# A change to a kernel

A Trainium2 kernel in raw Bass. Each change is traced through the code before it is run; then its result is given, and at the end why.

## The inputs

From the reference program:

~~~python
D_MODEL = 1024
BATCH = 1
SEQ = 256
DEPTH = 1
D_MIX = D_MODEL
HEAD_DIM = 64
MLSTM_HEADS = (D_MIX // 2) // HEAD_DIM
MOBA_HEADS = (D_MIX // 2) // HEAD_DIM
MLSTM_WIDTH = MLSTM_HEADS * HEAD_DIM
MOBA_WIDTH = MOBA_HEADS * HEAD_DIM
MLSTM_CHUNK = 128
CONV_WIDTH = 4
MOBA_BLOCK = 256
MOBA_TOPK = 3
MOBA_Q_CHUNK = 64
N_EXPERTS = 32
TOP_K = 4
D_FF = D_MODEL
SWIGLU_LIMIT = 7.0
SWIGLU_ALPHA = 1.702
PLE_DIM = 256
RMS_EPS = 1e-6
PROJ_COLS = 4 * MLSTM_WIDTH + 2 * MLSTM_HEADS + 3 * MOBA_WIDTH
kernel_name = "hymba_mlstm_moba_moe_block"
_drawn_inputs = setup_inputs
def setup_inputs(seed: int = 0) -> dict:
    key = jax.random.key(seed)
    ks = jax.random.split(key, 24)
    L = DEPTH
    def nrm(k, shape, scale):
        return jax.random.normal(k, shape, jnp.float32) * scale
    return {
        "x": nrm(ks[0], (BATCH, SEQ, D_MODEL), 1.0),
        "p": nrm(ks[1], (DEPTH, BATCH, SEQ, PLE_DIM), 1.0),
        "mix_norm_g": 1.0 + nrm(ks[2], (L, D_MODEL), 0.02),
        "w_in": nrm(ks[3], (L, D_MODEL, PROJ_COLS), D_MODEL ** -0.5),
        "conv_w": nrm(ks[4], (L, CONV_WIDTH, 2 * MLSTM_WIDTH), CONV_WIDTH ** -0.5),
        "conv_b": nrm(ks[5], (L, 2 * MLSTM_WIDTH), 0.02),
        "igate_b": nrm(ks[6], (L, MLSTM_HEADS), 0.1),
        "fgate_b": jnp.linspace(3.0, 6.0, MLSTM_HEADS, dtype=jnp.float32) + nrm(ks[7], (L, MLSTM_HEADS), 0.1),
        "mlstm_head_g": 1.0 + nrm(ks[8], (L, MLSTM_HEADS, HEAD_DIM), 0.02),
        "q_norm_g": 1.0 + nrm(ks[9], (L, HEAD_DIM), 0.02),
        "k_norm_g": 1.0 + nrm(ks[10], (L, HEAD_DIM), 0.02),
        "w_out": nrm(ks[11], (L, D_MIX, D_MODEL), D_MIX ** -0.5),
        "ffn_norm_g": 1.0 + nrm(ks[12], (L, D_MODEL), 0.02),
        "w_router": nrm(ks[13], (L, D_MODEL, N_EXPERTS), D_MODEL ** -0.5),
        "b_router": nrm(ks[14], (L, N_EXPERTS), 0.01),
        "w_gate_up": nrm(ks[15], (L, N_EXPERTS, D_MODEL, 2 * D_FF), D_MODEL ** -0.5),
        "b_gate_up": nrm(ks[16], (L, N_EXPERTS, 2 * D_FF), 0.02),
        "w_down": nrm(ks[17], (L, N_EXPERTS, D_FF, D_MODEL), D_FF ** -0.5),
        "b_down": nrm(ks[18], (L, N_EXPERTS, D_MODEL), 0.02),
        "ple_norm_g": 1.0 + nrm(ks[19], (L, D_MODEL), 0.02),
        "w_ple_gate": nrm(ks[20], (L, D_MODEL, D_MODEL), D_MODEL ** -0.5),
        "w_ple_proj": nrm(ks[21], (L, PLE_DIM, D_MODEL), PLE_DIM ** -0.5),
    }
def setup_inputs(seed=0):
    import zlib
    import numpy as np
    out = dict(_drawn_inputs(seed))
    spreads = {}
    factors = {'igate_b': 64.0,
     'q_norm_g': 4.822,
     'b_gate_up': 5.928,
     'b_down': 6.833,
     'ple_norm_g': 46.166}
    for name, (base, spread) in spreads.items():
        noise = np.random.default_rng([zlib.crc32(name.encode()), seed]).standard_normal(out[name].shape)
        drawn = base * np.exp(spread * noise) if base else spread * noise
        out[name] = __import__('jax').numpy.asarray(drawn.astype(out[name].dtype))
    for name, factor in factors.items():
        out[name] = (out[name] * factor).astype(out[name].dtype)
    return out
~~~

## The kernel

This version passes the check below. Parts that the changes do not touch are left out, as marked.

~~~python
from contextlib import ExitStack
import concourse.bass as bass
from concourse import mybir
F32 = mybir.dt.float32
I32 = mybir.dt.int32
U32 = mybir.dt.uint32
ALU = mybir.AluOpType
ACT = mybir.ActivationFunctionType
AX = mybir.AxisListType
P = 128
EPS = 1e-6
LIMIT = 7.0
ALPHA = 1.702
TOP_K = 4
MASKED = -1.0e30
RING = 6
SLOTS = 64
def hybrid_layer(nc, x, p, mix_norm_g, w_in, conv_w, conv_b, igate_b, fgate_b, mlstm_head_g, q_norm_g,
                 k_norm_g, w_out, ffn_norm_g, w_router, b_router, w_gate_up, b_gate_up, w_down, b_down,
                 ple_norm_g, w_ple_gate, w_ple_proj, out):
    S, D = x.shape[1:]
    H, DH = mlstm_head_g.shape[1:]
    E = w_router.shape[2]
    PLE = p.shape[3]
    K = D // P
    TT = S // P
    W = H * DH
    CONV = conv_w.shape[1]
    PAIRS = E // 2
    NB = 512
    HALVES = D // NB
    IG = 4 * W
    MB = IG + 2 * H
    SECTIONS = [MB, MB + W, MB + 2 * W, 0, W, 2 * W, 3 * W]
    CHUNK_QK, CHUNK_WO_B, CHUNK_PLE, CHUNK_WO_A = 3, 7, 8, 9
    J_NORM, J_VB, J_QK, J_V, J_O, J_WO_B, J_PLE, J_WO_A = 0, 4, 6, 14, 16, 18, 22, 26
    JOB_CHUNK = [0, 0, 1, 1, 2, 2, 3, 3, 3, 3, 4, 4, 4, 4, 5, 5, 6, 6] + [7] * 4 + [8] * 4 + [9] * 8
    JOBS = len(JOB_CHUNK)
    MOE0 = 10
    LATE = 16 * 10
    GATE_STEPS = 10
    POST = 7
    CONSTS = 16
    PER_PAIR = K + K // 2
    TRI = P + S
    ROWS = 10
    QUADS = TT * HALVES
# ... lines 48 to 50 left out
    with ctx:
        def sb(name, shape, dt=F32):
            return ctx.enter_context(nc.sbuf_tensor(name, shape, dt))
        def sem(name):
            return ctx.enter_context(nc.semaphore(name))
        hu = ctx.enter_context(nc.psum_tensor("hu", [P, 4, NB], F32))
        po = ctx.enter_context(nc.psum_tensor("po", [P, 2, NB], F32))
        aux = ctx.enter_context(nc.psum_tensor("aux", [P, 2, NB], F32))
        ring = sb("ring", [P, RING, 4096])
        ident = sb("ident", [P, P])
        tri = sb("tri", [P, P])
        before = sb("before", [P, P])
# ... lines 63 to 76 left out
        bias = sb("bias", [P, 2, NB])
        xt = sb("xt", [P, TT, D])
# ... lines 79 to 109 left out
        VX = TT * H * (DH + 1)
# ... lines 111 to 122 left out
        sel = dmat[:, 0, 0:P]
        onehot, ghot = (expo[:].rearrange("p a b -> p (a b)")[:, i * S:(i + 1) * S]
                        .rearrange("p (t e s) -> p t e s", t=TT, e=2) for i in range(2))
        ghotT = expo[:].rearrange("p a b -> p (a b)")[:, 2 * S:3 * S]
# ... lines 127 to 139 left out
        out_s = mixT[:].rearrange("p k s -> p (k s)")[:, D:2 * D]
# ... lines 141 to 149 left out
        chunk_done = sem("chunk_done")
# ... lines 151 to 220 left out
        y_done = sem("y_done")
        sel_ready = sem("sel_ready")
        onehot_ready = sem("onehot_ready")
        ghot_ready = sem("ghot_ready")
        ghotT_ps = sem("ghotT_ps")
        ghotT_ready = sem("ghotT_ready")
        xg_ps = sem("xg_ps")
        xg_ready = sem("xg_ready")
# ... lines 229 to 235 left out
        out_s_ready = sem("out_s_ready")
        scatter_ps = sem("scatter_ps")
# ... lines 238 to 250 left out
        def slot(n, width, parts):
            return ring[:, n % RING, 0:parts * width].rearrange("p (k n) -> p k n", n=width)
        def wait_chunk(eng, n):
            eng.wait_ge(ring_full[n % RING], 16 * (n // RING + 1))
        def last_of_chunk(j):
            return j + 1 == JOBS or JOB_CHUNK[j + 1] != JOB_CHUNK[j]
        def done_job(j, ins):
            ins.then_inc(chunk_done if last_of_chunk(j) else job_ps, 1)
        def wait_job(eng, j):
            if last_of_chunk(j):
                eng.wait_ge(chunk_done, JOB_CHUNK[j] + 1)
            else:
                eng.wait_ge(job_ps, sum(not last_of_chunk(i) for i in range(j + 1)))
        QUAD_BANKS = [hu[:, 2, :], hu[:, 3, :], po[:, 0, :], po[:, 1, :]]
        def quad(buf, q):
            return buf[:, q // HALVES, (q % HALVES) * NB:(q % HALVES + 1) * NB]
        block = ctx.enter_context(nc.Block())
        @block.sync
        def _(sp):
            for tt in range(TT):
                sp.dma_start(xt[:, tt, :], x_src[:, tt, :]).then_inc(x_loaded[tt], 16)
            def load(n, dst, src):
                if n >= RING:
                    sp.wait_ge(chunk_done, n - RING + 1)
                sp.dma_start(dst, src).then_inc(ring_full[n % RING], 16)
            sp.wait_ge(zero_ready, 1)
# ... lines 277 to 299 left out
            for j in range(4):
                sp.dma_start(bias[32 * j:32 * j + E, 0, :], b_gate_up[0][:, j * NB:(j + 1) * NB]).then_inc(late_loaded, 16)
            for j in range(HALVES):
                sp.dma_start(bias[32 * j:32 * j + E, 1, :], b_down[0][:, j * NB:(j + 1) * NB]).then_inc(late_loaded, 16)
            load(CHUNK_PLE, slot(CHUNK_PLE, D, PLE // P), w_pp_k)
            load(CHUNK_WO_A, slot(CHUNK_WO_A, D, 4), w_out_k[:, 0:4, :])
            def load_pair(it, pair):
                for c in range(PER_PAIR):
                    s = (MOE0 + c) % RING
                    sp.wait_ge(chunk_done, it * PER_PAIR + (MOE0 + c - RING + 1))
                    if c < K:
                        sp.dma_start(ring[:, s, :].rearrange("p (e n) -> p e n", e=2),
                                     gu_src[c, :, bass.ds(pair * 2, 2), :]).then_inc(ring_full[s], 16)
                    else:
                        j = c - K
                        sp.dma_start(ring[:, s, :].rearrange("p (e n) -> p e n", e=2),
                                     dn_src[j, :, bass.ds(pair * 2, 2), :]).then_inc(ring_full[s], 16)
# ... lines 317 to 324 left out
            for c in range(2):
                s = (MOE0 + c) % RING
                sp.wait_ge(chunk_done, npass * (PER_PAIR * PAIRS) + (MOE0 + c - RING + 1))
                sp.dma_start(slot(MOE0 + c, D, 4), w_pg_k[:, 4 * c:4 * c + 4, :]).then_inc(ring_full[s], 16)
            for q in range(QUADS):
                sp.wait_ge(fin_step, 2 * q + 2)
                sp.dma_start(quad(out_dst, q), quad(xs, q)).then_inc(stored, 16)
            sp.wait_ge(stored, 16 * TT * HALVES)
        @block.gpsimd
        def _(pool):
            g = nc.gpsimd
            g.memset(rows, 0.0).then_inc(zero_ready, 1)
            g.memset(w_if, 0.0).then_inc(zero_ready, 1)
            g.memset(ident[:], 0.0).then_inc(zero_ready, 1)
            g.memset(sel_gate[:], 0.0).then_inc(zero_ready, 1)
            pool.wait_ge(zero_ready, 4)
# ... lines 341 to 374 left out
            def mask_decay(h):
                pool.wait_ge(dmat_ready, h + 1)
                d = dmat[:, h % 2, :].rearrange("p (b s) -> p b s", b=3)[:, 0:3:2, :]
                g.tensor_tensor(d, d, tri[:].rearrange("p (o s) -> p o s", o=1).to_broadcast([P, 2, P]),
                                ALU.mult).then_inc(dmask_ready, 1)
            def head_squares(grp):
                pool.wait_ge(post_step, POST * grp + 4)
                c = grp * S
                g.tensor_tensor(hm[:, :, W + c:W + c + S], hm[:, :, c:c + S], hm[:, :, c:c + S], ALU.mult)\
                 .then_inc(post_sq, 1)
# ... lines 385 to 387 left out
            for tt in range(TT):
                pool.wait_ge(og_ready, tt + 1)
                g.tensor_tensor(og[:, tt, :], og[:, tt, :], g_head[:], ALU.mult).then_inc(ogg_ready, 1)
            for h in range(4, 7):
                mask_decay(h)
            head_squares(0)
            mask_decay(7)
            head_squares(1)
            pool.wait_ge(wr_loaded, 16)
            pool.wait_ge(cols_ready, 1)
            g.tensor_tensor(w_r[:], w_r[:], cols[:, :, 9:10].to_broadcast([P, K, E]), ALU.mult).then_inc(wr_ready, 1)
            pool.wait_ge(x2_ready, 12)
            g.memset(sel_expert[:], 0.0).then_inc(zero_ready, 1)
            pool.wait_ge(zero_ready, 10)
            for j in range(4):
                v = sel_expert[32 * j:32 * j + 32]
                g.affine_select(out=v, in_=v, compare_op=ALU.not_equal, fill=1.0, base=0,
                                pattern=[[-1, E], [0, SLOTS]], channel_multiplier=1).then_inc(sel_built, 1)
        @block.tensor
        def _(pe):
            mm = nc.tensor.matmul
            tr = nc.tensor.transpose
            def evacuated(j):
                if j < J_VB:
                    pe.wait_ge(normed_ready, j - J_NORM + 1)
# ... lines 413 to 424 left out
                else:
                    pe.wait_ge(x2_ready, QUADS + j - J_WO_A + 1)
            def job(j):
                n = JOB_CHUNK[j]
# ... lines 429 to 487 left out
            def norm_transposes(i):
                pe.wait_ge(normed_ready, i + 1)
                if i >= 2:
                    pe.wait_ge(bqT_ready, i - 1)
                elif i == 0:
                    pe.wait_ge(gate_step, GATE_STEPS)
                for j in range(4):
                    last = tr(aux[:, i % 2, j * P:(j + 1) * P], normed[:, i % 2, j * P:(j + 1) * P], ident[:])
                last.then_inc(normT_ps, 1)
# ... lines 497 to 505 left out
            def head_rows(h):
                return slice(DH * (h % 2), DH * (h % 2) + DH)
            def moba_scores(h):
                if h == 0:
                    pe.wait_ge(bqT_ready, 4)
                if h >= 2:
                    pe.wait_ge(bias_ready, h - 1)
                r = head_rows(h)
                q, k = bqT[r, h // 2, :], bqT[r, 4 + h // 2, :]
                mm(po[:, h % 2, 0:P], q[:, 0:P], k[:, 0:P], start=True, stop=True)
                mm(po[:, h % 2, P:TRI], q[:, P:S], k, start=True, stop=True).then_inc(bscore_ps, 1)
            def moba_transposes(h):
                pe.wait_ge(pn_ready, 2 * h + 2)
                if h == 0:
                    pe.wait_ge(acol_ready, 1)
                    pe.wait_ge(emc_ready, 1)
                if h >= 2:
                    pe.wait_ge(pnT_ready, h - 1)
                for b in range(3):
                    last = tr((aux[:, 0, :] if h % 2 else hu[:, 2, :])[:, b * P:(b + 1) * P],
                              smat[:, h % 2, b * P:(b + 1) * P], ident[:])
                last.then_inc(pnT_ps, 1)
            def moba_values(h):
                pe.wait_ge(pnT_ready, h + 1)
                if h == 0:
                    pe.wait_ge(vb_ready, TT)
                if h % 2 == 0 and h >= 4:
                    pe.wait_ge(bo_ready, h // 2 - 1)
                r = head_rows(h)
                v = vb[:, :, h * DH:(h + 1) * DH]
                bank = aux[:, 1, :] if h // 2 % 2 else hu[:, 3, :]
                mm(bank[r, 0:S], v[:, 0, :], dmat[:, h % 2, 0:S], start=True, stop=False)
                mm(bank[r, P:S], v[:, 1, :], dmat[:, h % 2, S:TRI], start=False, stop=True).then_inc(bo_ps, 1)
            moba_scores(0)
            moba_scores(1)
# ... lines 541 to 547 left out
            def mlstm_scores(h):
                pe.wait_ge(qk_ready, K)
                if h == 0:
                    pe.wait_ge(const_ready, CONSTS)
                    pe.wait_ge(pnT_ready, H)
                if h >= 2:
                    pe.wait_ge(smat_ready, h - 1)
                mm((aux[:, 0, :] if h % 2 else hu[:, 2, :])[:, 0:S], sel_head[:, h, :], negm[:], start=True, stop=True)
                r = head_rows(h)
                q, k = qkT[r, h // 2, :], qkT[r, 4 + h // 2, :]
                mm(po[:, h % 2, 0:S], k[:, 0:P], q, start=True, stop=True)
                mm(po[:, h % 2, S:TRI], k[:, P:S], q[:, P:S], start=True, stop=True).then_inc(mscore_ps, 1)
            def mlstm_num(h):
                pe.wait_ge(smat_ready, h + 1)
# ... lines 562 to 570 left out
                mm(bank[:, n:2 * n], s[:, P:S], vx[:, 0, h, :], start=True, stop=False)
                mm(bank[:, n:2 * n], s[:, S:TRI], vx[:, 1, h, :], start=False, stop=True).then_inc(num_ps, 1)
            def output_transposes(grp):
                pe.wait_ge(hm_ready, grp + 1)
                bank = aux[:, 0, :] if grp else hu[:, 2, :]
                for j in range(2):
                    for tt in range(TT):
                        c = grp * S + j * P
                        last = tr(bank[:, j * S + tt * P:j * S + (tt + 1) * P], hm[:, tt, c:c + P], ident[:])
                last.then_inc(hmT_ps, 1)
# ... lines 581 to 610 left out
            def quad_transposes(q):
                for j in range(4):
                    last = tr(QUAD_BANKS[q][:, j * P:(j + 1) * P], quad(xt, q)[:, j * P:(j + 1) * P], ident[:])
                last.then_inc(xq_ps, 1)
            def logits(tt):
                pe.wait_ge(xq_ready, HALVES * (tt + 1))
                for k in range(K):
                    last = mm(aux[:, tt, 0:E], hT[:, k, tt * P:(tt + 1) * P], w_r[:, k, :], start=(k == 0), stop=(k == K - 1))
                last.then_inc(logit_ps, 1)
            job(J_WO_A + 4)
            job(J_WO_A + 5)
            for q in range(2):
                pe.wait_ge(x2_ready, 2 * QUADS + q + 1)
                quad_transposes(q)
            job(J_WO_A + 6)
# ... lines 626 to 628 left out
            for q in range(2, 4):
                pe.wait_ge(x2_ready, 2 * QUADS + q + 1)
                quad_transposes(q)
            logits(1)
            pe.wait_ge(mask_ready, 1)
            mm(hu[:, 0, 0:E], before[:], mask[:, 0, :], start=True, stop=True)
            pe.wait_ge(mask_ready, 2)
            mm(hu[:, 0, E:2 * E], ones[:], mask[:, 0, :], start=True, stop=False)
            mm(hu[:, 0, E:2 * E], before[:], mask[:, 1, :], start=False, stop=True)
            mm(hu[:, 0, 2 * E:3 * E], ones[:], mask[:, 0, :], start=True, stop=False)
            mm(hu[:, 0, 2 * E:3 * E], ones[:], mask[:, 1, :], start=False, stop=True).then_inc(pos_ps, 1)
            def gather():
                for k in range(K):
                    for tt in range(TT):
                        last = mm(aux[:, k // 4, (k % 4) * P:(k % 4 + 1) * P], h2[:, tt, k * P:(k + 1) * P],
                                  onehot[:, tt, :, :].rearrange("p e s -> p (e s)"), start=(tt == 0), stop=(tt == TT - 1))
                last.then_inc(xg_ps, 1)
            pe.wait_ge(onehot_ready, 1)
            pe.wait_ge(xs_ready, 2 * TT)
            gather()
            pe.wait_ge(npass_ready, 1)
            npass = pe.value_load(npass_i[0:1, 0:1], min_val=1, max_val=S // SLOTS)
            with pe.Fori(0, npass) as ps:
                with pe.Fori(0, PAIRS) as pair:
                    it = ps * PAIRS + pair
                    pe.wait_ge(ghot_ready, it + 1)
                    pe.wait_ge(xg_ready, it * 2 + 2)
                    for tt in range(TT):
                        last = tr(aux[:, 0, tt * P:(tt + 1) * P], ghot[:, tt, :, :].rearrange("p e s -> p (e s)"), ident[:])
                    last.then_inc(ghotT_ps, 1)
                    pe.wait_ge(sel_ready, it + 1)
                    for j in range(4):
                        mm(hu[:, j, :], sel[32 * j:32 * j + E, :], bias[32 * j:32 * j + E, 0, :], start=True, stop=False, skip_group_check=True)
                    for k in range(K):
                        s = (MOE0 + k) % RING
                        pe.wait_ge(ring_full[s], it * 32 + 16 * ((MOE0 + k) // RING + 1))
                        for j in range(4):
                            for e in range(2):
                                last = mm(hu[e * SLOTS:(e + 1) * SLOTS, j, :], xg[:, k, e * SLOTS:(e + 1) * SLOTS],
                                          ring[:, s, e * 2048 + j * NB:e * 2048 + (j + 1) * NB],
                                          start=False, stop=(k == K - 1), skip_group_check=True)
                        last.then_inc(chunk_done, 1)
                    pe.wait_ge(onehot_ready, it + 2)
                    pe.wait_ge(ghotT_ready, it + 1)
                    gather()
                    pe.wait_ge(xg_ready, it * 2 + 4)
                    for c in range(2):
                        pe.wait_ge(act_ready, it * 2 + (c + 1))
                        for b in range(4):
                            c0 = (2 * c + b // 2) * 2 * P + b % 2
                            last = tr(aux[:, c, b * P:(b + 1) * P], act_s[:, c0:c0 - b % 2 + 2 * P:2], ident[:])
                        last.then_inc(actT_ps, 1)
                    for n in range(HALVES):
                        mm(po[:, n, :], sel[32 * n:32 * n + E, :], bias[32 * n:32 * n + E, 1, :], start=True, stop=False,
                           skip_group_check=True)
                    for j in range(K // 2):
                        c = K + j
                        s = (MOE0 + c) % RING
                        if j % 2 == 0:
                            pe.wait_ge(actT_ready, it * 2 + (j // 2 + 1))
                        pe.wait_ge(ring_full[s], it * 32 + 16 * ((MOE0 + c) // RING + 1))
                        for f in range(2):
                            for n in range(HALVES):
                                for e in range(2):
                                    o = (e * 2 + f) * D + n * NB
                                    last = mm(po[e * SLOTS:(e + 1) * SLOTS, n, :],
                                              actT[:, 2 * j + f, e * SLOTS:(e + 1) * SLOTS], ring[:, s, o:o + NB],
                                              start=False, stop=(j == K // 2 - 1 and f == 1),
                                              skip_group_check=True)
                        last.then_inc(chunk_done, 1)
                    for n in range(HALVES):
                        pe.wait_ge(out_s_ready, it * 2 + (n + 1))
                        for tt in range(TT):
                            last = mm(hu[:, tt * 2 + n, :], ghotT[:, tt * P:(tt + 1) * P], out_s[:, n * NB:(n + 1) * NB],
                                      start=True, stop=True)
                    last.then_inc(scatter_ps, 1)
                    pe.wait_ge(y_done, it * QUADS + QUADS)
            for q in range(QUADS):
                quad_transposes(q)
            for tt in range(TT):
                pe.wait_ge(hT_act, 8 + 4 * tt)
                pe.wait_ge(hT_dve, 8 + 4 * tt)
                for n in range(HALVES):
                    for k in range(K):
                        if tt == 0 and n == 0 and k % 4 == 0:
                            c = k // 4
                            pe.wait_ge(ring_full[(MOE0 + c) % RING], npass * (PAIRS * 32) + 16 * ((MOE0 + c) // RING + 1))
                        last = mm(hu[:, (tt * 2 + n) % 2, :] if tt == 0 else aux[:, n, :], hT[:, k, tt * P:(tt + 1) * P],
                                  slot(MOE0 + k // 4, D, 4)[:, k % 4, n * NB:(n + 1) * NB],
                                  start=(k == 0), stop=(k == K - 1))
                    last.then_inc(fin_ps, 1)
        @block.vector
        def _(dve):
            v = nc.vector
            def rstd(i):
                dve.wait_ge(root_ready, i + 1)
                v.reciprocal(stat[:, 16 + i:17 + i], stat[:, 8 + i:9 + i]).then_inc(rstd_ready, 1)
                dve.wait_ge(rstd_ready, i + 1)
                return stat[:, 16 + i:17 + i]
            for tt in range(TT):
                r = rstd(tt)
                v.tensor_scalar(xs[:, tt, :], xt[:, tt, :], r, None, ALU.mult).then_inc(xs_ready, 1)
            dve.wait_ge(cols_ps, 1)
            v.tensor_copy(cols[:].rearrange("p k r -> p (k r)"), aux[:, 0, 0:K * ROWS]).then_inc(cols_ready, 1)
            dve.wait_ge(cols_ready, 1)
            for k in range(4, K):
# ... lines 735 to 737 left out
            dve.wait_ge(gpart_ps, 1)
            v.tensor_copy(gpart, aux[:, 1, 0:S]).then_inc(gpart_ready, 1)
            def normed_half(i):
                ss = small[:, 0:H]
                dve.wait_ge(sq_ready, i + 1)
                v.tensor_reduce(ss, xs[:, i % 2, 0:W].rearrange("p (h d) -> p h d", h=H), AX.X, ALU.add).then_inc(nstat, 1)
                dve.wait_ge(nroot, i + 1)
                v.reciprocal(small[:, 3 * H:4 * H], small[:, 2 * H:3 * H]).then_inc(nstat, 1)
# ... lines 746 to 752 left out
            def normed_transposed(i):
                dve.wait_ge(normT_ps, i + 1)
                j, tt = 4 * (i // 2), i % 2
                v.tensor_scalar(bqT[:, j:j + 4, tt * P:(tt + 1) * P],
                                aux[:, i % 2, :].rearrange("p (j t) -> p j t", j=4),
                                cols[:, 0, 7 + i // 2:8 + i // 2], DH ** -0.5 if i < 2 else 1.0,
                                ALU.mult, ALU.mult).then_inc(bqT_ready, 1)
# ... lines 760 to 763 left out
            def gate(ins):
                n[0] += 1
                ins.then_inc(gate_step, 1)
                dve.wait_ge(gate_step, n[0])
# ... lines 768 to 788 left out
            def moba_max(h):
                dve.wait_ge(bscore_ps, h + 1)
                slope = 2.0 ** (-8.0 * (h + 1) / H)
                b = expo[:, h % 2, :]
                v.scalar_tensor_tensor(out=b, in0=dist[:], scalar=slope, in1=po[:, h % 2, 0:TRI],
                                       op0=ALU.mult, op1=ALU.add).then_inc(bias_ready, 1)
                dve.wait_ge(bias_ready, h + 1)
                v.tensor_reduce(negmax[:, h % 2, 0:1], b[:, 0:P], AX.X, ALU.max, negate=True).then_inc(bmax_ready, 1)
                v.tensor_reduce(negmax[:, h % 2, 1:2], b[:, P:TRI], AX.X, ALU.max, negate=True).then_inc(bmax_ready, 1)
# ... lines 798 to 800 left out
            for h in range(H):
# ... lines 802 to 812 left out
                for back in range(1, CONV):
                    dve.wait_ge(conv_step, CONV * h + back)
                    v.scalar_tensor_tensor(out=qkT[:, h, back:S], in0=src[:, 0:S - back],
                                           scalar=cols[:, h, 5 - back:6 - back], in1=qkT[:, h, back:S],
                                           op0=ALU.mult, op1=ALU.add).then_inc(conv_step, 1)
                if h + 2 < H:
                    moba_max(h + 2)
            def residual(j):
                wait_job(dve, j)
                i = j - J_WO_B if j < J_PLE else QUADS + j - J_WO_A
                if i >= QUADS:
                    dve.wait_ge(x2_ready, i - QUADS + 1)
                x_q = quad(xt, i % QUADS)
                v.tensor_tensor(x_q, x_q, hu[:, j % 2, :], ALU.add).then_inc(x2_ready, 1)
            post = [0]
            def step(ins):
                post[0] += 1
                ins.then_inc(post_step, 1)
                dve.wait_ge(post_step, post[0])
            def mlstm_output(grp):
                heads = slice(4 * grp, 4 * grp + 4)
                def st(c):
                    return small[:, 64 + 8 * c:72 + 8 * c].rearrange("p (t h) -> p t h", t=TT)
                def wide(c):
                    return st(c).rearrange("p t (h o) -> p t h o", o=1).to_broadcast([P, TT, 4, DH])
# ... lines 838 to 856 left out
            def routed(ins, wait=True):
                steps[0] += 1
                ins.then_inc(route, 1)
                if wait:
                    dve.wait_ge(route, steps[0])
            def route_tile(tt):
                dve.wait_ge(ss_ready, TT + HALVES * (tt + 1))
                c = 24 + 2 * tt
                v.tensor_tensor(stat[:, 2 + tt:3 + tt], stat[:, c:c + 1], stat[:, c + 1:c + 2], ALU.add).then_inc(sum_ready, 1)
                r = rstd(TT + tt)
                dve.wait_ge(late_loaded, LATE)
# ... lines 868 to 873 left out
                routed(v.tensor_tensor(eq[:, tt, :, :],
                                       iota_e[:].rearrange("p (e o) -> p e o", o=1).to_broadcast([P, E, TOP_K]),
                                       topf[:, tt, 0:TOP_K].rearrange("p (o k) -> p o k", o=1).to_broadcast([P, E, TOP_K]),
                                       ALU.is_equal))
                v.tensor_reduce(mask[:, tt, :], eq[:, tt, :, :], AX.X, ALU.add).then_inc(mask_ready, 1)
                v.tensor_scalar(stat[:, 32 + tt:33 + tt], top[:, tt, 0:1], -1.0, None, ALU.mult).then_inc(negtop_ready, 1)
                v.scalar_tensor_tensor(out=xs[:, tt, :], in0=xt[:, tt, :], scalar=r, in1=g_ffn[:],
                                       op0=ALU.mult, op1=ALU.mult).then_inc(xs_ready, 1)
            for h in range(H):
# ... lines 883 to 889 left out
                if h >= 2:
                    dve.wait_ge(num_ps, h - 1)
                v.scalar_tensor_tensor(out=smat[:, h % 2, :], in0=po[:, h % 2, 0:TRI], scalar=DH ** -0.5,
                                       in1=dmat[:, h % 2, :], op0=ALU.mult, op1=ALU.mult).then_inc(smat_ready, 1)
                if h >= 4:
# ... lines 895 to 898 left out
            dve.wait_ge(wr_loaded, 16)
            for j in range(2 * QUADS):
                residual(J_WO_A + j)
                if j == QUADS + 1 or j == 2 * QUADS - 1:
                    route_tile(j // 2 % 2)
            dve.wait_ge(pos_ps, 1)
            routed(v.scalar_tensor_tensor(out=posm[:, :, 0:E], in0=hu[:, 0, 0:TT * E].rearrange("p (t e) -> p t e", t=TT),
                                          scalar=1.0, in1=mask[:], op0=ALU.add, op1=ALU.mult))
            routed(v.tensor_scalar(posm[:, :, E:E + 2], posm[:, :, 0:2], -float(SLOTS), None, ALU.add))
            routed(v.tensor_reduce(cnt[:, 0:1], hu[:, 0, 2 * E:3 * E], AX.X, ALU.max), False)
            def one_hot(first):
                v.tensor_tensor(onehot, iota_s[:].rearrange("p (a b s) -> p a b s", a=1, b=1).to_broadcast([P, TT, 2, SLOTS]),
                                posm[:, :, first].rearrange("p t (e o) -> p t e o", o=1).to_broadcast([P, TT, 2, SLOTS]),
                                ALU.is_equal).then_inc(onehot_ready, 1)
            one_hot(slice(0, 2))
            dve.wait_ge(route, steps[0])
            for j in range(1, S // SLOTS):
                routed(v.tensor_scalar(cnt[:, j:j + 1], cnt[:, 0:1], float(j * SLOTS), None, ALU.is_gt), j == 3)
            routed(v.tensor_reduce(cnt[:, 4:5], cnt[:, 1:4], AX.X, ALU.add))
            v.tensor_scalar(npass_i[:], cnt[0:1, 4:5], 1.0, None, ALU.add).then_inc(npass_ready, 1)
            dve.wait_ge(route_exp, TT)
            routed(v.tensor_tensor(gates[:], gates[:], mask[:], ALU.mult))
            routed(v.tensor_reduce(stat[:, 34:36], gates[:], AX.X, ALU.add))
            routed(v.reciprocal(stat[:, 36:38], stat[:, 34:36]))
            for tt in range(TT):
                v.tensor_scalar(gates[:, tt, :], gates[:, tt, :], stat[:, 36 + tt:37 + tt], None, ALU.mult)\
                 .then_inc(gates_ready, 1)
            dve.wait_ge(gates_ready, TT)
            def add_y():
                for q in range(QUADS):
                    v.tensor_tensor(quad(xt, q), quad(xt, q), hu[:, q, :], ALU.add).then_inc(y_done, 1)
            dve.wait_ge(sel_built, 4)
            dve.wait_ge(npass_ready, 1)
            npass = dve.value_load(npass_i[0:1, 0:1], min_val=1, max_val=S // SLOTS)
            with dve.Fori(0, npass) as ps:
                with dve.Fori(0, PAIRS) as pair:
                    it = ps * PAIRS + pair
                    v.tensor_copy(sel.rearrange("p (e s) -> p e s", e=2), sel_expert[:, bass.ds(pair * 2, 2), :])\
                     .then_inc(sel_ready, 1)
                    dve.wait_ge(onehot_ready, it + 1)
                    gp = gates[:, :, bass.ds(pair * 2, 2)]
                    v.tensor_tensor(ghot, onehot, gp.rearrange("p t (e o) -> p t e o", o=1)
                                    .to_broadcast([P, TT, 2, SLOTS]), ALU.mult).then_inc(ghot_ready, 1)
                    dve.wait_ge(ghot_ready, it + 1)
                    dve.wait_ge(xg_ps, it + 1)
                    one_hot(bass.ds(pair * 2 + 2, 2))
                    dve.wait_ge(chunk_done, it * PER_PAIR + (MOE0 + K))
                    for c in range(2):
                        v.tensor_scalar(glu[:, c * NB:(c + 1) * NB], hu[:, c, :], LIMIT, None, ALU.min)\
                         .then_inc(glu_ready, 1)
                    for c in range(2):
                        v.tensor_scalar(lin[:, c * NB:(c + 1) * NB], hu[:, 2 + c, :], LIMIT, -LIMIT, ALU.min, ALU.max)\
                         .then_inc(lin_ready, 1)
                    dve.wait_ge(lin_ready, it * 2 + 2)
                    for c in range(2):
                        q = slice(c * NB, (c + 1) * NB)
                        dve.wait_ge(sig_ready, it * 2 + (c + 1))
                        v.tensor_tensor(glu[:, q], glu[:, q], sig[:, q], ALU.mult).then_inc(gated_ready, 1)
                        dve.wait_ge(gated_ready, it * 2 + (c + 1))
                        v.scalar_tensor_tensor(out=act_s[:, q], in0=lin[:, q], scalar=1.0, in1=glu[:, q],
                                               op0=ALU.add, op1=ALU.mult).then_inc(act_ready, 1)
                    dve.wait_ge(scatter_ps, it + 1)
                    add_y()
                    dve.wait_ge(y_done, it * QUADS + QUADS)
                dve.wait_ge(onehot_ready, ps * PAIRS + (PAIRS + 1))
                v.tensor_scalar(posm[:], posm[:], -float(SLOTS), None, ALU.add).then_inc(posm_step, 1)
                dve.wait_ge(posm_step, ps + 1)
            def quad_columns(q):
                dve.wait_ge(xq_ps, QUADS + q + 1)
                for j in range(4):
                    k = 4 * (q % HALVES) + j
                    v.tensor_scalar(hT[:, k, q // HALVES * P:(q // HALVES + 1) * P], QUAD_BANKS[q][:, j * P:(j + 1) * P],
                                    cols[:, k, 1:2], None, ALU.mult).then_inc(hT_dve, 1)
            for tt in range(TT):
                quad_columns(2 * tt + 1)
            for tt in range(TT):
                dve.wait_ge(ss_ready, 3 * TT + HALVES * (tt + 1))
                c = 28 + 2 * tt
                v.tensor_tensor(stat[:, 4 + tt:5 + tt], stat[:, c:c + 1], stat[:, c + 1:c + 2], ALU.add).then_inc(sum_ready, 1)
                rstd(2 * TT + tt)
            for q in range(QUADS):
                dve.wait_ge(fin_sig, q + 1)
                v.tensor_tensor(quad(xs, q), quad(lin2, q), quad(pple, q), ALU.mult).then_inc(fin_step, 1)
                dve.wait_ge(fin_step, 2 * q + 1)
                v.tensor_tensor(quad(xs, q), quad(xs, q), quad(xt, q), ALU.add).then_inc(fin_step, 1)
        @block.scalar
        def _(act):
            a = nc.scalar
            def root(i, src, wait):
                if wait:
                    act.wait_ge(sum_ready, i - 1)
                a.activation(stat[:, 8 + i:9 + i], src, ACT.Sqrt, scale=1.0 / D, bias=eps_t[:]).then_inc(root_ready, 1)
            act.wait_ge(const_ready, 2)
            for tt in range(TT):
                act.wait_ge(x_loaded[tt], 16)
                a.activation(xs[:, tt, :], xt[:, tt, :], ACT.Square, accum_out=stat[:, tt:tt + 1]).then_inc(ss_ready, 1)
                act.wait_ge(ss_ready, tt + 1)
                root(tt, stat[:, tt:tt + 1], False)
            act.wait_ge(cols_ready, 1)
            for k in range(4):
# ... lines 999 to 1001 left out
            for i in range(4):
# ... lines 1003 to 1006 left out
                act.wait_ge(nstat, 2 * i + 1)
                a.activation(small[:, 2 * H:3 * H], small[:, 0:H], ACT.Sqrt, scale=1.0 / DH, bias=eps_t[:]).then_inc(nroot, 1)
                if i == 0:
                    act.wait_ge(gate_step, 3)
                    a.activation(fln, fneg, ACT.Exp).then_inc(gate_act, 1)
                    act.wait_ge(gate_act, 1)
                    a.activation(fln, fln, ACT.Ln, bias=1.0).then_inc(gate_act, 1)
            act.wait_ge(gcol_ps, 1)
            a.activation(emc[:].rearrange("p t h -> p (t h)"), hu[:, 3, 0:TT * H], ACT.Exp).then_inc(emc_ready, 1)
# ... lines 1016 to 1018 left out
            def moba_exp(h):
                act.wait_ge(bmax_ready, 2 * h + 2)
                if h >= 2:
                    act.wait_ge(pnT_ps, h - 1)
                for tt, (lo, hi) in enumerate(((0, P), (P, TRI))):
                    a.activation(smat[:, h % 2, lo:hi], expo[:, h % 2, lo:hi], ACT.Exp, bias=negmax[:, h % 2, tt:tt + 1],
                                 accum_out=psum_[:, h % 2, tt:tt + 1]).then_inc(prob_ready, 1)
            def moba_pair(i):
                act.wait_ge(bo_ps, 2 * i + 2)
                a.copy(mixT[:, 4 + i, :], (aux[:, 1, :] if i % 2 else hu[:, 3, :])[:, 0:S]).then_inc(bo_ready, 1)
            moba_exp(0)
            moba_exp(1)
            for h in range(H):
                act.wait_ge(pnT_ps, h + 1)
                if h >= 2:
                    act.wait_ge(bo_ps, h - 1)
                a.copy(dmat[:, h % 2, :], (aux[:, 0, :] if h % 2 else hu[:, 2, :])[:, 0:TRI]).then_inc(pnT_ready, 1)
                if h + 2 < H:
                    moba_exp(h + 2)
# ... lines 1038 to 1043 left out
            def v_tile(tt):
                wait_job(act, J_V + tt)
                a.copy(vx[:, tt, :, 0:DH], hu[:, tt, :].rearrange("p (h d) -> p h d", h=H)).then_inc(v_ready, 1)
            def decay(h):
                act.wait_ge(expo_ready, 2 * h + 2)
                if h == 0:
                    act.wait_ge(bo_ps, H)
                a.activation(dmat[:, h % 2, :], expo[:, h % 2, :], ACT.Exp).then_inc(dmat_ready, 1)
            def numerator(h):
                act.wait_ge(num_ps, h + 1)
                a.copy(num[:, :, h, :], (aux[:, 1, :] if h % 2 else hu[:, 3, :])[:, 0:2 * (DH + 1)]
                       .rearrange("p (t d) -> p t d", t=TT)).then_inc(num_ready, 1)
            def ple_tile(q):
                wait_job(act, J_PLE + q)
                a.copy(quad(pple, q), hu[:, (J_PLE + q) % 2, :]).then_inc(pple_ready, 1)
            def head_roots(grp):
                act.wait_ge(post_step, POST * grp + 5)
                a.activation(small[:, 88:96], small[:, 80:88], ACT.Sqrt, scale=1.0 / DH, bias=eps_t[:]).then_inc(post_act, 1)
            def output_tile(grp):
                act.wait_ge(hmT_ps, grp + 1)
                a.copy(mixT[:, 2 * grp:2 * grp + 2, :].rearrange("p k s -> p (k s)"),
                       aux[:, 0, :] if grp else hu[:, 2, :]).then_inc(hmT_ready, 1)
            v_tile(0)
            moba_pair(3)
# ... lines 1068 to 1089 left out
            def quad_squares(q, col):
                a.activation(quad(junk, q), quad(xt, q), ACT.Square, accum_out=stat[:, col:col + 1]).then_inc(ss_ready, 1)
            for q in range(QUADS):
                act.wait_ge(x2_ready, 2 * QUADS + q + 1)
                quad_squares(q, 24 + q)
                if q % 2 == 1:
                    root(TT + q // 2, stat[:, 2 + q // 2:3 + q // 2], True)
                act.wait_ge(xq_ps, q + 1)
                tt, n = divmod(q, HALVES)
                a.copy(hT[:, 4 * n:4 * n + 4, tt * P:(tt + 1) * P], QUAD_BANKS[q].rearrange("p (j t) -> p j t", j=4))\
                 .then_inc(xq_ready, 1)
            for tt in range(TT):
                act.wait_ge(negtop_ready, tt + 1)
                a.activation(gates[:, tt, :], lg[:, tt, :], ACT.Exp, bias=stat[:, 32 + tt:33 + tt]).then_inc(route_exp, 1)
            def gathered(count):
                act.wait_ge(xg_ps, count)
                for c in range(2):
                    a.copy(xg[:, 4 * c:4 * c + 4, :].rearrange("p k s -> p (k s)"), aux[:, c, :]).then_inc(xg_ready, 1)
            gathered(1)
            act.wait_ge(npass_ready, 1)
            npass = act.value_load(npass_i[0:1, 0:1], min_val=1, max_val=S // SLOTS)
            with act.Fori(0, npass) as ps:
                with act.Fori(0, PAIRS) as pair:
                    it = ps * PAIRS + pair
                    act.wait_ge(ghotT_ps, it + 1)
                    a.copy(ghotT, aux[:, 0, 0:S]).then_inc(ghotT_ready, 1)
                    for c in range(2):
                        act.wait_ge(glu_ready, it * 2 + (c + 1))
                        a.activation(sig[:, c * NB:(c + 1) * NB], glu[:, c * NB:(c + 1) * NB], ACT.Sigmoid,
                                     scale=ALPHA).then_inc(sig_ready, 1)
                    gathered(it + 2)
                    for c in range(2):
                        act.wait_ge(actT_ps, it * 2 + (c + 1))
                        a.copy(actT[:, 4 * c:4 * c + 4, :].rearrange("p k s -> p (k s)"), aux[:, c, :])\
                         .then_inc(actT_ready, 1)
                    act.wait_ge(chunk_done, it * PER_PAIR + (MOE0 + PER_PAIR))
                    for n in range(HALVES):
                        a.copy(out_s[:, n * NB:(n + 1) * NB], po[:, n, :]).then_inc(out_s_ready, 1)
            act.wait_ge(y_done, npass * (PAIRS * QUADS))
            for q in range(QUADS):
                quad_squares(q, 28 + q)
            for tt in range(TT):
                q = 2 * tt
                act.wait_ge(xq_ps, QUADS + q + 1)
                for j in range(4):
                    a.activation(hT[:, j, tt * P:(tt + 1) * P], QUAD_BANKS[q][:, j * P:(j + 1) * P], ACT.Copy,
                                 scale=cols[:, j, 1:2]).then_inc(hT_act, 1)
            for tt in range(TT):
                root(2 * TT + tt, stat[:, 4 + tt:5 + tt], True)
            for q in range(QUADS):
                tt, n = divmod(q, HALVES)
                act.wait_ge(rstd_ready, 2 * TT + tt + 1)
                act.wait_ge(fin_ps, q + 1)
                a.activation(quad(lin2, q), hu[:, n, :] if tt == 0 else aux[:, n, :], ACT.Sigmoid,
                             scale=stat[:, 16 + 2 * TT + tt:17 + 2 * TT + tt]).then_inc(fin_sig, 1)
_INS = ['x', 'p', 'mix_norm_g', 'w_in', 'conv_w', 'conv_b', 'igate_b', 'fgate_b', 'mlstm_head_g', 'q_norm_g',
        'k_norm_g', 'w_out', 'ffn_norm_g', 'w_router', 'b_router', 'w_gate_up', 'b_gate_up', 'w_down', 'b_down',
        'ple_norm_g', 'w_ple_gate', 'w_ple_proj']
def kernel(**inputs):
    import numpy as np
    import concourse.bacc as bacc
    from concourse.bass_utils import run_bass_kernel_spmd
    nc = bacc.Bacc("TRN2", target_bir_lowering=False, num_devices=1)
    arrays, args = {}, []
    for name in _INS:
        a = np.ascontiguousarray(inputs[name])
        arrays[f"in_{name}"] = a
        args.append(nc.dram_tensor(f"in_{name}", a.shape, mybir.dt.from_np(a.dtype), kind="ExternalInput").ap())
    args.append(nc.dram_tensor("out_x", inputs["x"].shape, F32, kind="ExternalOutput").ap())
# ... lines 1159 to 1162 left out
~~~

## The check

Each version is built for the chip and then run in the instruction-level simulator with its race detector on. The run must end, and the outputs must be finite and agree with the reference within bounds. A version can fail by a data race, a semaphore race, a deadlock, NaN or inf, wrong values, a read of memory that it has not written, or a refusal by the build. The simulator fills memory that was never written with NaN and refuses most reads of bytes that still belong to an earlier tile.

## Change 1, to the kernel above

~~~diff
--- before.py
+++ after.py
@@ -397,6 +397,8 @@
             pool.wait_ge(cols_ready, 1)
             g.tensor_tensor(w_r[:], w_r[:], cols[:, :, 9:10].to_broadcast([P, K, E]), ALU.mult).then_inc(wr_ready, 1)
             pool.wait_ge(x2_ready, 12)
+            g.memset(ghotT, 0.0).then_inc(ghotT_ready, 1)
+            g.memset(out_s, 0.0).then_inc(out_s_ready, HALVES)
             g.memset(sel_expert[:], 0.0).then_inc(zero_ready, 1)
             pool.wait_ge(zero_ready, 10)
             for j in range(4):
@@ -642,7 +644,13 @@
                     for tt in range(TT):
                         last = mm(aux[:, k // 4, (k % 4) * P:(k % 4 + 1) * P], h2[:, tt, k * P:(k + 1) * P],
                                   onehot[:, tt, :, :].rearrange("p e s -> p (e s)"), start=(tt == 0), stop=(tt == TT - 1))
-                last.then_inc(xg_ps, 1)
+                    if k % 4 == 3:
+                        last.then_inc(xg_ps, 1)
+            def scatter(tt):
+                for n in range(HALVES):
+                    last = mm(po[:, n, :], ghotT[:, tt * P:(tt + 1) * P], out_s[:, n * NB:(n + 1) * NB],
+                              start=True, stop=True)
+                last.then_inc(scatter_ps, 1)
             pe.wait_ge(onehot_ready, 1)
             pe.wait_ge(xs_ready, 2 * TT)
             gather()
@@ -651,33 +659,46 @@
             with pe.Fori(0, npass) as ps:
                 with pe.Fori(0, PAIRS) as pair:
                     it = ps * PAIRS + pair
-                    pe.wait_ge(ghot_ready, it + 1)
-                    pe.wait_ge(xg_ready, it * 2 + 2)
-                    for tt in range(TT):
-                        last = tr(aux[:, 0, tt * P:(tt + 1) * P], ghot[:, tt, :, :].rearrange("p e s -> p (e s)"), ident[:])
-                    last.then_inc(ghotT_ps, 1)
-                    pe.wait_ge(sel_ready, it + 1)
-                    for j in range(4):
-                        mm(hu[:, j, :], sel[32 * j:32 * j + E, :], bias[32 * j:32 * j + E, 0, :], start=True, stop=False, skip_group_check=True)
                     for k in range(K):
+                        if k == 0:
+                            pe.wait_ge(xg_ready, it * 2 + 2)
+                        if k == 1:
+                            pe.wait_ge(sel_ready, it + 1)
+                            for j in range(4):
+                                mm(hu[:, j, :], sel[32 * j:32 * j + E, :], bias[32 * j:32 * j + E, 0, :], start=False,
+                                   stop=False, skip_group_check=True)
+                        if k == 2:
+                            pe.wait_ge(out_s_ready, it * 2 + 2)
+                            pe.wait_ge(ghotT_ready, it + 1)
+                            scatter(0)
+                        if k == 4:
+                            pe.wait_ge(y_done, it * QUADS + 2)
+                            scatter(1)
+                        if k == 5:
+                            pe.wait_ge(ghot_ready, it + 1)
+                            for tt in range(TT):
+                                last = tr(aux[:, 0, tt * P:(tt + 1) * P], ghot[:, tt, :, :].rearrange("p e s -> p (e s)"),
+                                          ident[:])
+                            last.then_inc(ghotT_ps, 1)
                         s = (MOE0 + k) % RING
                         pe.wait_ge(ring_full[s], it * 32 + 16 * ((MOE0 + k) // RING + 1))
                         for j in range(4):
                             for e in range(2):
                                 last = mm(hu[e * SLOTS:(e + 1) * SLOTS, j, :], xg[:, k, e * SLOTS:(e + 1) * SLOTS],
                                           ring[:, s, e * 2048 + j * NB:e * 2048 + (j + 1) * NB],
-                                          start=False, stop=(k == K - 1), skip_group_check=True)
+                                          start=(k == 0), stop=(k == K - 1), skip_group_check=True)
                         last.then_inc(chunk_done, 1)
                     pe.wait_ge(onehot_ready, it + 2)
-                    pe.wait_ge(ghotT_ready, it + 1)
+                    pe.wait_ge(ghotT_ready, it + 2)
                     gather()
-                    pe.wait_ge(xg_ready, it * 2 + 4)
                     for c in range(2):
+                        pe.wait_ge(xg_ready, it * 2 + (3 + c))
                         pe.wait_ge(act_ready, it * 2 + (c + 1))
                         for b in range(4):
                             c0 = (2 * c + b // 2) * 2 * P + b % 2
                             last = tr(aux[:, c, b * P:(b + 1) * P], act_s[:, c0:c0 - b % 2 + 2 * P:2], ident[:])
                         last.then_inc(actT_ps, 1)
+                    pe.wait_ge(y_done, it * QUADS + QUADS)
                     for n in range(HALVES):
                         mm(po[:, n, :], sel[32 * n:32 * n + E, :], bias[32 * n:32 * n + E, 1, :], start=True, stop=False,
                            skip_group_check=True)
@@ -696,13 +717,12 @@
                                               start=False, stop=(j == K // 2 - 1 and f == 1),
                                               skip_group_check=True)
                         last.then_inc(chunk_done, 1)
-                    for n in range(HALVES):
-                        pe.wait_ge(out_s_ready, it * 2 + (n + 1))
-                        for tt in range(TT):
-                            last = mm(hu[:, tt * 2 + n, :], ghotT[:, tt * P:(tt + 1) * P], out_s[:, n * NB:(n + 1) * NB],
-                                      start=True, stop=True)
-                    last.then_inc(scatter_ps, 1)
-                    pe.wait_ge(y_done, it * QUADS + QUADS)
+            pe.wait_ge(out_s_ready, npass * (2 * PAIRS) + 2)
+            pe.wait_ge(ghotT_ready, npass * PAIRS + 1)
+            for tt in range(TT):
+                pe.wait_ge(y_done, npass * (PAIRS * QUADS) + 2 * tt)
+                scatter(tt)
+            pe.wait_ge(y_done, npass * (PAIRS * QUADS) + QUADS)
             for q in range(QUADS):
                 quad_transposes(q)
             for tt in range(TT):
@@ -924,15 +944,17 @@
                 v.tensor_scalar(gates[:, tt, :], gates[:, tt, :], stat[:, 36 + tt:37 + tt], None, ALU.mult)\
                  .then_inc(gates_ready, 1)
             dve.wait_ge(gates_ready, TT)
-            def add_y():
-                for q in range(QUADS):
-                    v.tensor_tensor(quad(xt, q), quad(xt, q), hu[:, q, :], ALU.add).then_inc(y_done, 1)
+            def add_y(tt):
+                for n in range(HALVES):
+                    q = tt * HALVES + n
+                    v.tensor_tensor(quad(xt, q), quad(xt, q), po[:, n, :], ALU.add).then_inc(y_done, 1)
             dve.wait_ge(sel_built, 4)
             dve.wait_ge(npass_ready, 1)
             npass = dve.value_load(npass_i[0:1, 0:1], min_val=1, max_val=S // SLOTS)
             with dve.Fori(0, npass) as ps:
                 with dve.Fori(0, PAIRS) as pair:
                     it = ps * PAIRS + pair
+                    dve.wait_ge(chunk_done, it * PER_PAIR + MOE0)
                     v.tensor_copy(sel.rearrange("p (e s) -> p e s", e=2), sel_expert[:, bass.ds(pair * 2, 2), :])\
                      .then_inc(sel_ready, 1)
                     dve.wait_ge(onehot_ready, it + 1)
@@ -940,8 +962,12 @@
                     v.tensor_tensor(ghot, onehot, gp.rearrange("p t (e o) -> p t e o", o=1)
                                     .to_broadcast([P, TT, 2, SLOTS]), ALU.mult).then_inc(ghot_ready, 1)
                     dve.wait_ge(ghot_ready, it + 1)
-                    dve.wait_ge(xg_ps, it + 1)
+                    dve.wait_ge(xg_ps, it * 2 + 2)
                     one_hot(bass.ds(pair * 2 + 2, 2))
+                    for tt in range(TT):
+                        dve.wait_ge(scatter_ps, it * TT + (tt + 1))
+                        add_y(tt)
+                    dve.wait_ge(y_done, it * QUADS + QUADS)
                     dve.wait_ge(chunk_done, it * PER_PAIR + (MOE0 + K))
                     for c in range(2):
                         v.tensor_scalar(glu[:, c * NB:(c + 1) * NB], hu[:, c, :], LIMIT, None, ALU.min)\
@@ -957,12 +983,12 @@
                         dve.wait_ge(gated_ready, it * 2 + (c + 1))
                         v.scalar_tensor_tensor(out=act_s[:, q], in0=lin[:, q], scalar=1.0, in1=glu[:, q],
                                                op0=ALU.add, op1=ALU.mult).then_inc(act_ready, 1)
-                    dve.wait_ge(scatter_ps, it + 1)
-                    add_y()
-                    dve.wait_ge(y_done, it * QUADS + QUADS)
                 dve.wait_ge(onehot_ready, ps * PAIRS + (PAIRS + 1))
                 v.tensor_scalar(posm[:], posm[:], -float(SLOTS), None, ALU.add).then_inc(posm_step, 1)
                 dve.wait_ge(posm_step, ps + 1)
+            for tt in range(TT):
+                dve.wait_ge(scatter_ps, npass * (PAIRS * TT) + (tt + 1))
+                add_y(tt)
             def quad_columns(q):
                 dve.wait_ge(xq_ps, QUADS + q + 1)
                 for j in range(4):
@@ -1102,10 +1128,10 @@
                 act.wait_ge(negtop_ready, tt + 1)
                 a.activation(gates[:, tt, :], lg[:, tt, :], ACT.Exp, bias=stat[:, 32 + tt:33 + tt]).then_inc(route_exp, 1)
             def gathered(count):
-                act.wait_ge(xg_ps, count)
                 for c in range(2):
+                    act.wait_ge(xg_ps, count + (c + 1))
                     a.copy(xg[:, 4 * c:4 * c + 4, :].rearrange("p k s -> p (k s)"), aux[:, c, :]).then_inc(xg_ready, 1)
-            gathered(1)
+            gathered(0)
             act.wait_ge(npass_ready, 1)
             npass = act.value_load(npass_i[0:1, 0:1], min_val=1, max_val=S // SLOTS)
             with act.Fori(0, npass) as ps:
@@ -1117,7 +1143,7 @@
                         act.wait_ge(glu_ready, it * 2 + (c + 1))
                         a.activation(sig[:, c * NB:(c + 1) * NB], glu[:, c * NB:(c + 1) * NB], ACT.Sigmoid,
                                      scale=ALPHA).then_inc(sig_ready, 1)
-                    gathered(it + 2)
+                    gathered(it * 2 + 2)
                     for c in range(2):
                         act.wait_ge(actT_ps, it * 2 + (c + 1))
                         a.copy(actT[:, 4 * c:4 * c + 4, :].rearrange("p k s -> p (k s)"), aux[:, c, :])\
@@ -1125,8 +1151,8 @@
                     act.wait_ge(chunk_done, it * PER_PAIR + (MOE0 + PER_PAIR))
                     for n in range(HALVES):
                         a.copy(out_s[:, n * NB:(n + 1) * NB], po[:, n, :]).then_inc(out_s_ready, 1)
-            act.wait_ge(y_done, npass * (PAIRS * QUADS))
             for q in range(QUADS):
+                act.wait_ge(y_done, npass * (PAIRS * QUADS) + QUADS + (q + 1))
                 quad_squares(q, 28 + q)
             for tt in range(TT):
                 q = 2 * tt
~~~

### Trace

**Step 1. Hunks in diff order.**
- Pool: after `x2_ready` 12, memset of `ghotT` (`ghotT_ready` +1) and of `out_s` (`out_s_ready` +2).
- PE `gather`: `xg_ps` now rises at k=3 and k=7. A new `scatter(tt)` writes po banks 0 and 1 and raises `scatter_ps` by 1.
- PE loop: k=0 opens hu with start=True, and the bias follows at k=1. Scatters of the previous trip's result come at k=2 and k=4, the ghot transposes at k=5. Later waits are renumbered, and `y_done` is awaited before the po bias.
- PE tail: the in-trip scatter into hu goes; a final scatter pair follows the loops.
- DVE: `add_y(tt)` reads po and moves before the glu step. There is a new `chunk_done` wait before `sel`, an `xg_ps` renumber, and a final `add_y` pair.
- ACT: `gathered` waits per bank, and the final squares wait on `y_done` per quad.

**Step 2. Pool memsets.** Does anything still use those bytes? `out_s` is elements 1024:2048 of mixT's flattened free dimension, the k=4..7 blocks that WO_B used. `ghotT` is elements 512:768 of expo, above `onehot` and `ghot`. `pool.wait_ge(x2_ready, 12)` stands after both rounds of WO_A residuals, so the projections have finished and the decay values were already consumed. Other aliases in lines 127 to 139 are left out, so that part stays unseen. The increment is HALVES = 2 on a compute instruction. The Trainium skill's key constraints give 1 for compute semaphores, but no printed line shows how the builder treats 2, so this remains a small build risk. Both memsets write SBUF, which Pool can reach.

**Step 3. hu accumulation.** At k=0, e=0 writes partitions 0-63 and e=1 writes 64-127, both with start=True. They cover separate quadrants, so by the Trainium skill's PSUM page neither clears the other's bits. The k=1 bias matmul, start=False over all 128 partitions, finds the bits set and adds. The sum is the same as before, in a different order.
May k=0 overwrite hu while DVE reads it? On trip `it`, the previous trip's transposes waited `act_ready` up to it*2. DVE reached those increments after `lin_ready`, and after `sig_ready`, which needs `glu_ready`. All four hu reads are therefore over. On trip 0, `npass_ready` follows the DVE reads of hu bank 0. The `xq_ready` and `xs_ready` waits cover the other banks' earlier readers.

**Step 4. gather counts.** The first gather brings `xg_ps` to 2. `gathered(0)` waits 1 and 2, giving `xg_ready` 2, and PE at it=0 waits 2. In trip 0 the second gather gives 3 and 4; `gathered(2)` waits 3 and 4; PE waits `xg_ready` 3, then 4. At it=7 the values are 17 and 18 on both sides. DVE's `it * 2 + 2` is 2 at it=0, so `one_hot` overwrites `onehot` only after the preceding gather has finished reading it. While ACT reads aux bank 0, PE writes bank 1, so there is no bank conflict.

**Step 5. ghotT and out_s.** Trip 0 needs `out_s_ready` 2 and `ghotT_ready` 1, both from Pool. ACT can add to `ghotT_ready` only after `ghotT_ps` 1, issued at k=5 after the k=2 wait. It adds to `out_s_ready` later still, so different producers cannot satisfy the same wait early. At it=1 the needs are 4 and 2, which equal the memsets plus one trip. At k=5 both scatters precede the transpose on PE. Matmuls complete in program order by the TensorE page, so ACT's overwrite of `ghotT` comes after their reads. `ghotT_ready` it+2 then protects aux bank 0 before the gather.

**Step 6. po.** From it=1 on, scatter(0) follows `out_s_ready` it*2+2, so ACT has finished reading the old po. DVE waits `scatter_ps` it*2+1 and adds two quads; `y_done` becomes it*4+2, which k=4 awaits. Scatter(1) raises `scatter_ps` to it*2+2, and `y_done` becomes it*4+4. PE waits for that before the po bias. At it=0 the `y_done` values are 2 and 4; at it=7 they are 30 and 32. The first trip multiplies zeros by zeros and adds zero.

**Step 7. sel and progress inside a trip.** DVE's `chunk_done` wait is 10 at it=0 and 22 at it=1. The latter is the end of the previous trip, so the old `sel` has been read. PE reaches that count before it asks for `sel_ready` at k=1, hence no cycle there. DVE issues `one_hot` before its scatter wait, and PE asks for `onehot_ready` it+2 only after k=7. DVE's wait for `chunk_done` 18 follows its `add_y`, which PE serves at k=2 and k=4. The loop advances.

**Step 8. After the loops, PE and DVE.** With N = npass trips over 16 pairs, loop increments give `y_done` = 64N, four per trip. The prologue zero-add is inside trip 0, so it is already part of that 64N. PE waits `out_s_ready` 32N+2 and `ghotT_ready` 16N+1, both matching. For tt=0 it waits `y_done` 64N, for tt=1 64N+2, then 64N+4. DVE waits `scatter_ps` 32N+1 and 32N+2, and each `add_y` adds 2. The final value is 64N+4, so PE passes.

**Step 9. After the loops, ACT.** The new line is `act.wait_ge(y_done, npass * (PAIRS * QUADS) + QUADS + (q + 1))`. For q=0 it asks for 64N+5, for q=3 64N+8. With N=1 that is 69 to 72 against a final count of 68. Could other increments supply the rest? The only printed increment of `y_done` is in `add_y`, called twice per trip and twice afterwards. A hidden earlier increment is excluded as a remedy by the old code: there PE waited `it * QUADS + QUADS` to protect hu and ACT waited exactly 64N for finished quads, with DVE alone as producer. The formula counts trip 0's add a second time, as if it lay outside the 64N.

**Step 10. Consequence.** ACT stops before `quad_squares(0, 28)`. `ss_ready` never reaches the 3*TT+2 = 8 that DVE awaits after its quad columns. ACT's `hT_act` increments and final roots are also absent, so PE halts at `hT_act` 8 and DVE stays blocked. `fin_step` never rises, and SP waits forever before the first store. This holds for every npass from 1 to 4 and on every schedule.

**Step 11. Weighing.** The transposes of xt at the tail follow `y_done` 64N+4, and the aux and po hand-overs close. The remaining doubts are the unseen aliases of the memset targets and the increment of 2; neither is shown to fail. The unreachable `y_done` count is certain from the printed lines. The forecast is a hang, with ACT waiting for 64N+5 when the semaphore ends at 64N+4.

Verdict before the run: it deadlocks (chance of passing: 3 in 100).

### Result

The version deadlocked.

~~~text
DeadlockException: Deadlock detected!
simulate(): machine quiescent with 9 timeline(s) still parked — deadlock:
  The program has branches, so an instruction said to be still to come may never run.
  Core 0: ACT is stuck at I-2131 (Activation, kernel.py:1117): y_done (Sem186) is 68 and must be >= 69. Everything found on this core that adds to it has run; DVE I-1816 (TensorTensor, kernel.py:950) is the last in program order.
  Core 0: PL is stuck at I-2184 (EventSemaphore, just after kernel.py:406): barrier_Pool_Activation_PE_DVE_SP_gather (Sem96) is 0 and must be >= 4. SP I-2181 (Drain, just after kernel.py:331) would add 1, but comes 5 instructions after I-343, where SP is stuck; 3 more instructions would add to it.
  Core 0: DVE is stuck at I-1828 (TensorTensor, kernel.py:1003): ss_ready (Sem119) is 6 and must be >= 8. ACT I-2131 (Activation, kernel.py:1117) would add 1, but ACT is stuck at it; 3 more instructions would add to it.
  Core 0: SP is stuck at I-343 (DMACopy, kernel.py:331): fin_step (Sem205) is 0 and must be >= 2. DVE I-1838 (TensorTensor, kernel.py:1007) would add 1, but comes 6 instructions after I-1828, where DVE is stuck; 7 more instructions would add to it.
  Core 0: PE is stuck at I-1251 (EventSemaphore, just before kernel.py:736): hT_act (Sem138) is 4 and must be >= 8.
~~~

## Trying a fix

Step 9 found this fault. ACT's `y_done` line reads 68 and must be >= 69: with npass 1, that is 64 + 4 reached against 64 + QUADS + 1 asked. A repair can drop the extra QUADS and keep the per-quad waits, since quad q finishes at 64N + q + 1.

~~~diff
--- before.py
+++ after.py
@@ -1153,5 +1153,5 @@
                         a.copy(out_s[:, n * NB:(n + 1) * NB], po[:, n, :]).then_inc(out_s_ready, 1)
             for q in range(QUADS):
-                act.wait_ge(y_done, npass * (PAIRS * QUADS) + QUADS + (q + 1))
+                act.wait_ge(y_done, npass * (PAIRS * QUADS) + (q + 1))
                 quad_squares(q, 28 + q)
             for tt in range(TT):
~~~

The four waits become 64N+1 to 64N+4, exactly the counts DVE's final `add_y` calls produce in quad order. ACT then squares finished quads, and the `ss_ready`, `hT_act`, `fin_step` and barrier waits can follow. The new risk is that the first squares write `junk` while `scatter(1)` may still read `ghotT` and `out_s`; the earlier squares beside the WO_A jobs make an alias unlikely. Wrong sums hidden by the hang are a smaller doubt. Chance of passing: 88 in 100.

The patched version passed the check.

The run confirms that ACT's four waits can all be met and that nothing hidden behind the hang fails the check; the patched version was not run on a chip. The patch cures the fault: each square still waits for its quad's last add, and the per-quad overlap with the final scatters is kept. That `junk` shares no bytes with `ghotT` or `out_s` was inferred, since its allocation is left out. The reason given for it was weak: the printed load for the WO_A jobs takes only the first four blocks of `w_out_k`, so they are no evidence about `out_s`, which is the last four blocks of `mixT`. The pass is better evidence, because the squares of quads 0 and 1 are not ordered against `scatter(1)` and the race detector was on.

## Why change 1 failed

The deciding rule is arithmetic on the code: a wait must not exceed the sum of all increments of its semaphore. The Trainium skill's page on debugging hangs lists unsatisfiable semaphore waits as a cause, so a chip would hang too (not run). Before the change, the adds came inside their own trip, and ACT waited for exactly the loops' total before any square, so no offset was needed.

The trace in hindsight. The forecast was right. Step 9 decided it, and step 10 named the blocked waits on ACT, DVE, PE and SP that the message shows.

Step 2 rested partly on left-out lines for the aliases of `ghotT` and `out_s`, and it doubted the increment by `HALVES`. The failing run already showed that this increment builds and that the loops run to the end in the simulator. The patched version keeps both memsets and passes, so neither doubt is a fault for this check. What a chip does with that increment was not tested.

To carry over. When a change delays a loop's consumer by one trip and adds an epilogue, sum every increment of the semaphore, loop trips plus epilogue, and compare the total with each tail wait on every engine. The dummy first trip is already inside the loop's count.
